# A change to a kernel

A Trainium2 kernel in raw Bass. Each change is traced through the code before it is run; then its result is given, and at the end why.

## The inputs

From the reference program:

~~~python
D_MODEL = 2048
BATCH = 1
SEQ = 256
DEPTH = 2
DEC_BATCH = 8
DEC_SEQ = 4
PAST_LEN = 2048
PAGE_SIZE = 128
N_MIXERS = 2
N_A_LAYERS = (DEPTH + 1) // 2
N_B_LAYERS = DEPTH // 2
A_HEADS = 8
A_DK = D_MODEL // (2 * A_HEADS)
A_DV = D_MODEL // A_HEADS
A_CHUNK = 64
B_EXPAND = 2
B_DINNER = B_EXPAND * D_MODEL
B_HEADDIM = 64
B_HEADS = B_DINNER // B_HEADDIM
B_GROUPS = 8
B_DSTATE = 128
B_DCONV = 4
B_CONV_DIM = B_DINNER + 2 * B_GROUPS * B_DSTATE
B_CHUNK = 128
D_FF = 5632
FFN_CONV = 3
EPS = 1e-6
kernel_name = 'hybrid_mlstm_mamba2_convffn_step'
F32 = jnp.float32
_drawn_inputs = setup_inputs
def setup_inputs(seed: int = 0) -> dict:
    key = jax.random.key(seed)
    ks = iter(jax.random.split(key, 48))
    def nrm(shape, scale):
        return scale * jax.random.normal(next(ks), shape, F32)
    a_cols = 2 * A_HEADS * A_DK + 2 * A_HEADS * A_DV + 2 * A_HEADS
    b_cols = B_DINNER + B_CONV_DIM + B_HEADS
    i_bias = nrm((N_A_LAYERS, A_HEADS), 0.1)
    f_bias = jnp.linspace(3.0, 6.0, A_HEADS, dtype=F32)[None] + nrm((N_A_LAYERS, A_HEADS), 0.1)
    dt0 = jnp.exp(jax.random.uniform(next(ks), (N_B_LAYERS, B_HEADS), F32, math.log(1e-3), math.log(1e-1)))
    b_dt_bias = dt0 + jnp.log(-jnp.expm1(-dt0))
    b_A_log = jnp.log(jax.random.uniform(next(ks), (N_B_LAYERS, B_HEADS), F32, 1.0, 16.0))
    return {
        'x_prompt': nrm((BATCH, SEQ, D_MODEL), 1.0),
        'x_sample': nrm((DEC_BATCH, DEC_SEQ, D_MODEL), 1.0),
        'state_mlstm_C': nrm((N_A_LAYERS, DEC_BATCH, A_HEADS, A_DK, A_DV), 0.3),
        'state_mlstm_n': nrm((N_A_LAYERS, DEC_BATCH, A_HEADS, A_DK), 0.3),
        'state_mlstm_m': nrm((N_A_LAYERS, DEC_BATCH, A_HEADS), 1.0),
        'state_ssm': nrm((N_B_LAYERS, DEC_BATCH, B_HEADS, B_HEADDIM, B_DSTATE), 0.5),
        'state_ssm_conv': nrm((N_B_LAYERS, DEC_BATCH, B_DCONV - 1, B_CONV_DIM), 1.0),
        'state_ffn_conv': nrm((DEPTH, DEC_BATCH, FFN_CONV - 1, 2 * D_FF), 1.0),
        'norm_mix': 1.0 + nrm((DEPTH, D_MODEL), 0.05),
        'norm_ffn': 1.0 + nrm((DEPTH, D_MODEL), 0.05),
        'norm_final': 1.0 + nrm((D_MODEL,), 0.05),
        'a_w_in': nrm((N_A_LAYERS, D_MODEL, a_cols), D_MODEL ** -0.5),
        'a_b_if': jnp.concatenate([i_bias, f_bias], axis=-1),
        'a_w_out': nrm((N_A_LAYERS, A_HEADS * A_DV, D_MODEL), (A_HEADS * A_DV) ** -0.5),
        'b_w_in': nrm((N_B_LAYERS, D_MODEL, b_cols), D_MODEL ** -0.5),
        'b_conv_w': nrm((N_B_LAYERS, B_DCONV, B_CONV_DIM), B_DCONV ** -0.5),
        'b_conv_b': nrm((N_B_LAYERS, B_CONV_DIM), 0.02),
        'b_dt_bias': b_dt_bias,
        'b_A_log': b_A_log,
        'b_D': 1.0 + nrm((N_B_LAYERS, B_HEADS), 0.1),
        'b_norm_w': 1.0 + nrm((N_B_LAYERS, B_DINNER), 0.05),
        'b_w_out': nrm((N_B_LAYERS, B_DINNER, D_MODEL), B_DINNER ** -0.5),
        'f_w_up': nrm((DEPTH, D_MODEL, 2 * D_FF), D_MODEL ** -0.5),
        'f_conv_w': nrm((DEPTH, FFN_CONV, 2 * D_FF), FFN_CONV ** -0.5),
        'f_conv_b': nrm((DEPTH, 2 * D_FF), 0.02),
        'f_w_down': nrm((DEPTH, D_FF, D_MODEL), D_FF ** -0.5),
    }
def setup_inputs(seed=0):
    import zlib
    import numpy as np
    out = dict(_drawn_inputs(seed))
    spreads = {}
    factors = {'f_conv_b': 3.875}
    for name, (base, spread) in spreads.items():
        noise = np.random.default_rng([zlib.crc32(name.encode()), seed]).standard_normal(out[name].shape)
        drawn = base * np.exp(spread * noise) if base else spread * noise
        out[name] = __import__('jax').numpy.asarray(drawn.astype(out[name].dtype))
    for name, factor in factors.items():
        out[name] = (out[name] * factor).astype(out[name].dtype)
    return out
~~~

## The kernel

This version passes the check below. Parts that the changes do not touch are left out, as marked.

~~~python
from contextlib import ExitStack
import numpy as np
import concourse.bass as bass
from concourse import mybir
F32 = mybir.dt.float32
F32R = mybir.dt.float32r
ACT = mybir.ActivationFunctionType
ALU = mybir.AluOpType
P = 128
D_MODEL = 2048
KT = D_MODEL // P
TP, NB, SL = 256, 8, 4
TS = NB * SL
T = TP + TS
A_HEADS, A_DK, A_DV = 8, 128, 256
# ... lines 16 to 59 left out
class Count:
    def __init__(self, base, *terms):
        self.base, self.terms = base, terms
    def plus(self, n):
        return Count(self.base + n, *self.terms)
    def times(self, n):
        return Count(self.base * n, *[(r, s * n) for r, s in self.terms])
# ... lines 67 to 73 left out
    def value(self):
# ... lines 75 to 78 left out
def wait(eng, sem, count):
    if isinstance(count, int):
        count = Count(count)
    if count.base <= 0:
        return
    eng.wait_ge(sem, count.value)
# ... lines 85 to 98 left out
def trunk(nc, d, o):
    with ExitStack() as ctx:
        def sb(name, shape, dt=F32, stack=ctx):
            return stack.enter_context(nc.sbuf_tensor(name, shape, dt))
# ... lines 103 to 127 left out
        with ExitStack() as st:
            ones = sb("ones", [P, P], F32, st)
            seg_drop = sb("seg_drop", [8, T], F32, st)
            a_small = sb("a_small", [8, 2 + NB], F32, st)
            a_out_hi = sb("a_out_hi", [P, KT, T], F32R, st)
            a_out_lo = sb("a_out_lo", [P, KT, T], F32R, st)
            a_io = sb("a_io", [P, 2, 6, T], F32, st)
            a_c = sb("a_c", [P, 2, NB, A_DV], F32, st)
            a_cp = sb("a_cp", [P, A_DV], F32, st)
            a_n = sb("a_n", [P, A_HEADS, NB], F32, st)
            a_nnew = sb("a_nnew", [P, A_HEADS, 1 + NB], F32, st)
            a_mnew = sb("a_mnew", [8, 1 + NB], F32, st)
            a_rows = sb("a_rows", [P, 9, T], F32, st)
            a_pick = sb("a_pick", [P, 8], F32, st)
            a_two = sb("a_two", [P, 2, T + TS], F32R, st)
            a_acol = sb("a_acol", [P, 8, 3], F32, st)
            a_wcol = sb("a_wcol", [P, 8, 3], F32, st)
            a_sel = sb("a_sel", [P, P], F32R, st)
            a_dec = sb("a_dec", [P, SC], F32, st)
# ... lines 147 to 155 stand in the diff
        with ExitStack() as st:
            act_hi = sb("act_hi", [P, FH, T], F32R, st)
            act_lo = sb("act_lo", [P, FH, T], F32R, st)
            f_old = sb("f_old", [P, 2 * FT, NB * 2], F32, st)
            f_new = sb("f_new", [P, 2 * FT, (1 + NB) * 2], F32, st)
            f_pad = sb("f_pad", [P, 4, FP], F32, st)
            f_u = sb("f_u", [P, 4, FP], F32, st)
            f_act = sb("f_act", [P, 2, T], F32, st)
        BP = 3 + TP + NB * (3 + SL)
        with ExitStack() as st:
            b_out_hi = sb("b_out_hi", [P, KT, T], F32R, st)
            b_out_lo = sb("b_out_lo", [P, KT, T], F32R, st)
            b_io = sb("b_io", [P, 2, 10, T], F32, st)
            b_sT = sb("b_sT", [P, NB, P], F32, st)
            b_s = sb("b_s", [P, NB, P], F32, st)
            b_sp = sb("b_sp", [P, P], F32, st)
            b_old = sb("b_old", [P, 6, NB * 3], F32, st)
            b_new = sb("b_new", [P, 6, (1 + NB) * 3], F32, st)
            b_pad = sb("b_pad", [P, 2, BP], F32, st)
            b_u = sb("b_u", [P, BP], F32, st)
            b_rows = sb("b_rows", [P, 3, T], F32, st)
            b_nac2 = sb("b_nac2", [P, T], F32R, st)
            b_amp = sb("b_amp", [64, 1], F32, st)
            b_fade = sb("b_fade", [P, 32, NB], F32, st)
            b_eas = sb("b_eas", [P, 64], F32, st)
            b_nac = sb("b_nac", [P, B_GROUPS, 3, 8], F32, st)
            b_dtc = sb("b_dtc", [P, B_GROUPS, 3, 8], F32, st)
            b_end = sb("b_end", [P, B_GROUPS, 3, 8], F32, st)
            b_sel = sb("b_sel", [P, 2, P], F32R, st)
# ... lines 185 to 193 stand in the diff
        a_qm = a_rows[:, 0, :].rearrange("p (b x) -> p b x", x=TS + SL)
        a_qm_of = [a_rows[:, 0, TS * b:TS * (b + 1)] for b in range(NB)]
        a_ys = a_rows[:, 1, 0:A_DV]
        a_nq = a_sum[:, P:P + TS]
        b_tmp = b_xdt[0:64, 0:2, 0:T]
        b_ea4 = b_xdt[0:64, 0, 0:P].rearrange("p (j t) -> p j t", j=4)
        b_spread = b_xdt[0:64, 1, 0:64 * NB]
        b_cm = b_rows[:, 1, :].rearrange("p (b x) -> p b x", x=TS + SL)
        b_cm_of = [b_rows[:, 1, TS * b:TS * (b + 1)] for b in range(NB)]
        b_ys = b_rows[:, 2, 0:P]
        b_th = work[:, :, :].rearrange("p a t -> p (a t)")[:, 0:BP]
        ps = ctx.enter_context(nc.psum_tensor("ps", [P, 8, 512], F32))
        M0, M1, M2, M3 = 4, 5, 6, 7
        raw_landed = [sem("raw_landed0"), sem("raw_landed1")]
        w_high, w_low, front_done, chunk_done, proj_taken, res_added = map(sem, (
            "w_high", "w_low", "front_done", "chunk_done", "proj_taken", "res_added"))
        consts_in, norm_w_in, y_weighted, y_ready, y_stored = map(sem, (
            "consts_in", "norm_w_in", "y_weighted", "y_ready", "y_stored"))
        x_in = [sem(f"x_in{n}") for n in range(4)]
# ... lines 213 to 242 left out
        gb_faded, gb_spread, b_cmr, b_yraw, b_ysr, b_gsum = map(sem, (
            "gb_faded", "gb_spread", "b_cmr", "b_yraw", "b_ysr", "b_gsum"))
        b_yst, b_decayed, b_sadd, b_spr, b_yg, b_gsq, b_gms, b_groot, b_gn, b_ghi, b_glo = map(sem, (
            "b_yst", "b_decayed", "b_sadd", "b_spr", "b_yg", "b_gsq", "b_gms", "b_groot", "b_gn", "b_ghi",
            "b_glo"))
        b_s_in, b_sT_in, b_s_out, b_sp_out, b_steps, b_xhigh, b_xlow, b_blow = map(sem, (
            "b_s_in", "b_sT_in", "b_s_out", "b_sp_out", "b_steps", "b_xhigh", "b_xlow", "b_blow"))
# ... lines 250 to 261 left out
        def _(sp):
# ... lines 263 to 299 left out
            def b_in(u, c):
                for j, t in enumerate(B_SLOTS):
                    load(c.plus(j), d["wb_in"][u.times(10).plus(t).value], CH)
            def b_out(part, c):
                with sp.Fori(0, C_PART // 2) as i:
                    for j in range(2):
                        load(c.plus(j).add(i, 2), d["wb_out"][part.times(C_PART).plus(j).add(i, 2).value], CH)
# ... lines 307 to 325 left out
        def _(pe):
# ... lines 327 to 344 left out
            def mm(out, lhs, rhs, start=True, stop=True):
                return nc.tensor.matmul(out, lhs, rhs, start=start, stop=stop, skip_group_check=True)
# ... lines 347 to 349 left out
            def norm(k):
                wait(pe, sq_added, KT * (k + 1))
                mm(ps[:, M0, 0:T], mean_mat[:], sumsq[:]).then_inc(mean_ready, 1)
            def first_project(c, bank, k):
                gemm(c, bank, hn_hi, hn_lo, range(KT), each=lambda t: wait(pe, hn_lo_ready, k * KT + t + 1))
            def score_blocks(bank, keys, queries):
                mm(ps[:, bank, 0:TP], keys[:, 0:P], queries[:, 0:TP])
                mm(ps[:, bank, TP:TP + P], keys[:, P:TP], queries[:, P:TP])
                return mm(ps[0:TS, bank, TP + P:SC], keys[:, TP:T], queries[:, TP:T])
# ... lines 359 to 370 left out
            def a_mix(u, p, j):
                q, k, v0, v1 = (a_io[:, p, n, :] for n in range(4))
                if j == 0:
# ... lines 374 to 378 left out
                    mm(ps[:, M1, 0:T + TS], a_sel[:], a_two[:, 0, :]).then_inc(a_scores, 1)
                    turn_blocks(M2, k)
                    turn_blocks(M3, v0).then_inc(a_kv0, 1)
                if j == 1:
# ... lines 383 to 385 left out
                    mm(ps[:, M3, 0:T], a_sel[:], a_two[:, 1, 0:T]).then_inc(a_v1, 1)
                if j == 2:
# ... lines 388 to 390 left out
                    for b in range(NB):
                        g = b % 4
                        m = mm(ps[TS * g:TS * (g + 1), M3, 0:A_DV], a_qm_of[b], a_c[:, p, b, :], b < 4, b >= 4)
                    m.then_inc(a_yraw, 1)
                    for e in range(2):
                        ec = slice(e * P, (e + 1) * P)
                        mm(ps[:, M0 + e, 0:TP], a_vt[:, 0, ec], a_prob[:, 0:TP], True, False)
                        mm(ps[:, M0 + e, P:TP], a_vt[:, 1, ec], a_prob[:, TP:TP + P], False, False)
                        mm(ps[:, M0 + e, TP:T], a_vt[:, 2, ec], a_prob[:, TP + P:SC], False, False)
                    wait(pe, a_summed, u.plus(1))
                    mm(ps[:, M2, 0:P], ones[:], a_prob[:, 0:P])
                    mm(ps[:, M2, P:T], ones[:], a_sum[:])
                    wait(pe, a_ysr, u.plus(1))
                    for e in range(2):
                        m = mm(ps[:, M0 + e, TP:T], a_ys[:, e * P:(e + 1) * P], fold[:], False, True)
                    m.then_inc(a_num, 1)
                if j == 3:
                    wait(pe, a_htmp, u.plus(1).times(2))
                    wait(pe, a_vmask, u.plus(1))
                    mm(ps[:, M3, 0:A_DV + 1], a_kw[:, 0, :], a_vt[:, 0, :], True, False)
                    mm(ps[:, M3, 0:A_DV + 1], a_kw[:, 1, :], a_vt[:, 1, :], False, True)
                    mm(ps[:, M3, A_DV + 1:A_DV + 1 + NB], a_kw[:, 2, :], in_batch[:])
                    for n in range(3):
                        mm(ps[:, M0 + n, :], a_k3[:], a_vm[:, 2 * n:2 * n + 2, :]).then_inc(a_cupd, 1)
                if j == 4:
                    wait(pe, a_cadd, u.times(4).plus(1))
                    mm(ps[:, M0, :], a_k3[:], a_vm[:, 6:8, :]).then_inc(a_cupd, 1)
# ... lines 418 to 484 left out
                    pe.sem_inc(pe_passed, 1)
                    down_four(h, 0, FIRST_DOWN)
                    with pe.Fori(0, KT // 4 - 1) as i:
                        down_four(h, i + 1, DOWN)
                up_four(0, 0, True)
                half(0, 1)
                half(1, 0)
            ffn(0, C_F0, N_F0, EA_F0, ED_F0, 1)
            first_project(Count(C_BGATE), (N_BIN - 1) % 4, 2)
            norm(2)
            def gate_columns_b():
                pe.wait_ge(gb_rows, 1)
                for n, row in enumerate((0, 1, 2)):
                    for b in range(3):
                        w = P if b < 2 else TS
                        m = nc.tensor.transpose(ps[0:w, M1 if n < 2 else M2, 192 * (n % 2) + 64 * b:192 * (n % 2) + 64 * b + 64],
                                                b_rows[0:64, row, b * P:b * P + w], ident[0:64, 0:64])
                pe.wait_ge(gb_faded, 1)
# ... lines 503 to 508 stand in the diff
                    wait(pe, b_silu, u.plus(1).times(6))
                    wait(pe, b_groot, u)
                    wait(pe, b_ysr, u.times(4))
                    wait(pe, b_sadd, u.times(8))
                    wait(pe, b_spr, u.times(4))
                    score_blocks(M0, bT, cT)
                    turn_blocks(M1, bT)
                    for k in range(4):
                        turn(ps[:, M2, k * P:(k + 1) * P], b_io[:, p, 2 + k, 0:P])
                        m = turn(ps[:, M3, k * P:(k + 1) * P], b_io[:, p, 2 + k, P:TP])
                    m.then_inc(b_cbx, 1)
                if j in (1, 3, 5, 7):
                    k = (j - 1) // 2
                    if j == 1:
                        wait(pe, b_xt_out, u.plus(1))
                        for n in range(4):
                            m = turn(ps[0:TS, M2, n * P:(n + 1) * P], b_io[:, p, 2 + n, TP:T])
                        m.then_inc(b_xs, 1)
                        wait(pe, b_cbx_out, u.plus(1))
                    else:
                        wait(pe, b_sadd, u.times(8).plus(2 * k))
# ... lines 530 to 542 stand in the diff
                    wait(pe, b_xs_out, u.plus(1))
                    wait(pe, b_yg, u.times(4).plus(k))
                    wait(pe, b_ysr, u.times(4).plus(k + 1))
                    halves = [(slice(64 * e, 64 * (e + 1)), slice(k * P + 64 * e, k * P + 64 * (e + 1))) for e in range(2)]
                    for e, (rows, hc) in enumerate(halves):
                        mm(ps[rows, M2, 0:TP], b_xdt[:, 0, hc], b_dec[:, e, 0:TP], True, False)
                    for e, (rows, hc) in enumerate(halves):
# ... lines 550 to 555 stand in the diff
                    wait(pe, b_spr, u.times(4).plus(k))
                    for half in range(2):
                        mm(ps[:, M0 + half, :], b_x3[:], b_bm[:, 4 * half:4 * half + 4, :])
                    mm(ps[:, M3, 0:P], b_xw[:, 0, :], b_bt[:, 0, :], True, False)
                    mm(ps[:, M3, 0:P], b_xw[:, 1, :], b_bt[:, 1, :], False, True).then_inc(b_yst, 1)
                if j == 9:
                    wait(pe, b_gsum, u.plus(1).times(2))
                    wait(pe, b_yg, u.plus(1).times(4))
                    mm(ps[:, M2, 0:T], mean_mat[:], b_io[:, p, 2, :], True, False)
                    wait(pe, b_gsq, u.plus(1).times(4))
                    mm(ps[:, M2, 0:T], mean_mat[:], b_io[:, p, 5, :], False, True).then_inc(b_gms, 1)
            def b_group(u, p, c, mixed, outs=None):
                for j in range(10):
                    if outs is not None:
                        wait(pe, proj_taken, u.times(10).plus(EA_BIN + j - 1))
                        gemm(c.plus(in_place(p, j)), 2 + j % 2, hn_hi, hn_lo, range(KT))
                        if j == 1:
                            wait(pe, proj_taken, u.times(10).plus(EA_BIN))
                        if with_out(p, j):
# ... lines 575 to 625 left out
            mm(ps[:, M0, 0:T], mean_mat[:], sumsq[:], True, False)
            wait(pe, squared, 5 * KT)
            mm(ps[:, M0, 0:T], mean_mat[:], work[:, 1, :], False, True).then_inc(mean_ready, 1)
        @block.scalar
        def _(act):
# ... lines 631 to 648 left out
            def new_tile(buf, t, added, sq, k):
                wait(act, res_added, added)
                wait(act, sq_added, sq.plus(-1))
                A(work[:, buf, :], x[:, t.value, :], ACT.Square).then_inc(squared, 1)
                if k == 4:
                    at = t.value
                    w = norm_w[:, 4, at:at + 1] if isinstance(at, int) else norm_w[:, 4, bass.ds(at, 1)]
                    A(x[:, at, :], x[:, at, :], ACT.Copy, scale=w).then_inc(y_weighted, 1)
                elif k is not None:
                    input_high(k, t.value)
# ... lines 659 to 734 left out
            def a_mix(u, p, j):
                h = u.value
                if j == 1:
# ... lines 738 to 744 left out
                    for n in range(2):
                        A(a_k3[n * TS:(n + 1) * TS, :], ps[0:TS, M2, 2 * P:3 * P], ACT.Copy, scale=a_wcol[0:TS, h, 2:3])
                    for n in (0, 2):
                        A(a_v3[n * TS:(n + 1) * TS, 0:P], ps[0:TS, M3, 2 * P:3 * P], ACT.Copy)
                    A(a_vt[:, 0:2, 0:P], ps[:, M3, 0:2 * P].rearrange("p (b e) -> p b e", b=2), ACT.Copy)
                    A(a_vt[0:TS, 2, 0:P], ps[0:TS, M3, 2 * P:3 * P], ACT.Copy).then_inc(a_kv0_tok, 1)
                    wait(act, a_dlog, u.plus(1))
                    A(a_dec[:], a_dec[:], ACT.Exp, scale=-1.0).then_inc(a_dexp, 1)
                if j == 2:
# ... lines 754 to 757 left out
                    for n in (0, 2):
                        A(a_v3[n * TS:(n + 1) * TS, P:2 * P], ps[0:TS, M2, 2 * P:3 * P], ACT.Copy)
                    A(a_em[:], ps[:, M3, 0:T], ACT.Exp, scale=-1.0).then_inc(a_v1_tok, 1)
                if j == 3:
                    for e in range(2):
                        wait(act, a_htmp, u.times(2).plus(e + 1))
                        A(a_out_hi[:, u.times(2).plus(e).value, :], a_h[:, e, :], ACT.Copy).then_inc(a_hhi, 1)
                if j == 4:
                    wait(act, a_cupd, u.times(4).plus(1))
                    wait(act, a_cp_out, u.times(16))
                    A(a_nnew[:, h, 0:1], ps[:, M3, A_DV:A_DV + 1], ACT.Copy)
                    A(a_cp[:], ps[:, M3, 0:A_DV], ACT.Copy).then_inc(a_cp_ready, 1)
# ... lines 770 to 791 left out
            def ffn(layer, c0, ea0, ed0, k):
                first = 2 * FT * layer
                def half(h):
                    last = layer == 1 and h == 1
                    def pair(i, par, first_pair=False):
                        m = Count(first // 2 + par).add(h, FH).add(i, 2)
                        for j in range(2):
# ... lines 799 to 811 left out
                            w = lambda tap: f_conv[:, layer, n.value, tap:tap + 1]
# ... lines 813 to 815 left out
                        A(act_hi[:, Count(par).add(i, 2).value, :], f_act[:, par, :], ACT.Copy).then_inc(f_ahi, 1)
# ... lines 817 to 829 left out
            def gates_b(j):
# ... lines 831 to 839 left out
                if j == 6:
# ... lines 841 to 843 left out
                    A(b_ea4, b_rows[0:64, 0, TP:T].unsqueeze(1).to_broadcast([64, 4, TS]), ACT.Exp,
                      scale=-1.0).then_inc(gb_faded, 1)
            def gate_columns_b():
# ... lines 847 to 854 left out
                for e in range(2):
                    rows = slice(64 * e, 64 * (e + 1))
                    m = A(b_fade[rows, :, :], ps[rows, M3, :].rearrange("p (m e b) -> p e m b", e=2, b=NB)[:, e, :, :],
# ... lines 858 to 860 left out
            def b_first_tap(u, p, slot):
# ... lines 862 to 864 left out
                if j < 6:
                    wait(act, b_silu, n)
                    w = lambda tap: b_conv[:, n.value, tap:tap + 1]
# ... lines 868 to 878 left out
            def samples_high(n):
                wait(act, b_xwr, n.plus(1))
                A(b_x3[0:TS, :], b_xw[0:TS, 2, :], ACT.Copy)
                A(b_x3[TS:2 * TS, :], b_xw[0:TS, 2, :], ACT.Copy).then_inc(b_xhigh, 1)
            def b_mix(u, p, j):
                if j == 1:
# ... lines 885 to 891 left out
                    for n in (0, 2):
                        A(b_b3[n * TS:(n + 1) * TS, :], ps[0:TS, M1, 2 * P:3 * P], ACT.Copy)
                    A(b_bt[0:TS, 2, :], ps[0:TS, M1, 2 * P:3 * P], ACT.Copy).then_inc(b_cbx_out, 1)
                if j in (2, 4, 6, 8):
                    k = (j - 2) // 2
                    n = u.times(4).plus(k)
                    wait(act, b_yraw, n.plus(1))
                    wait(act, b_yst, n.times(2))
                    for e in range(2):
                        head = n.times(2).plus(e).value
                        col = slice(head, head + 1) if isinstance(head, int) else bass.ds(head, 1)
                        m = A(b_ys[:, 64 * e:64 * (e + 1)], ps[:, M3, P + 64 * e:P + 64 * (e + 1)], ACT.Copy, scale=b_eas[:, col])
# ... lines 904 to 908 left out
                if j in (3, 5, 7, 9):
# ... lines 910 to 913 left out
                    A(b_sp[:], ps[:, M3, 0:P], ACT.Copy).then_inc(b_spr, 1)
# ... lines 915 to 963 left out
        def _(dve):
            own = Own(dve, dve_own)
            V = nc.vector
            STT, TT, TS_ = V.scalar_tensor_tensor, V.tensor_tensor, V.tensor_scalar
# ... lines 968 to 979 left out
            def norm(k, between=None):
# ... lines 981 to 983 left out
                V.reciprocal(rstd[:], rstd[:]).then_inc(rstd_ready, 1)
                wait(dve, rstd_ready, k + 1)
            def input_low(k, t):
                wait(dve, hn_hi_ready, t.plus(KT * k + 1))
                t = t.value
                w = norm_w[:, k, t:t + 1] if isinstance(t, int) else norm_w[:, k, bass.ds(t, 1)]
                STT(hn_lo[:, t, :], x[:, t, :], w, hn_hi[:, t, :].bitcast(F32), ALU.mult, ALU.subtract).then_inc(hn_lo_ready, 1)
            def down(c0, n0, last=False, k=None):
                def four(i, tail, order=DOWN):
                    for n, (j, q) in enumerate(order):
                        ahead = tail and j == 3
                        if q == 1:
                            wait(dve, chunk_done, c0.plus(n + 1).add(i, 8))
                            t = Count(j).add(i, 4).value
# ... lines 998 to 1006 left out
            def out_chunk(c, n0, m, t, k=None, then=None):
                front(c.plus(2))
                wait(dve, chunk_done, c.plus(1))
                for e in range(2):
                    xt = x[:, t.plus(e).value, :]
# ... lines 1012 to 1024 left out
                cols = slice(n * PART, (n + 1) * PART)
                TT(w_lo[:, c, cols], w_raw[:, c, cols], w_hi[:, c, cols].bitcast(F32),
                   ALU.subtract).then_inc(w_low if n % 2 else part_low, 1)
            for n in range(4):
                split_part(0, n)
                if n == 0:
                    dve.wait_ge(norm_w_in, 16)
                for t in range(4 * n, 4 * n + 4):
                    input_low(0, Count(t))
            for n in range(4):
                split_part(1, n)
            split(Count(2))
            dve.wait_ge(consts_in, N_CONSTS)
            own.link(TT(fold[:], ident[:, 0:TS], ident[:, TS:2 * TS], ALU.add))
            own.link(TT(fold[:], fold[:], ident[:, 2 * TS:3 * TS], ALU.add))
            TT(fold[:], fold[:], ident[:, 3 * TS:P], ALU.add)
            TT(a_pick[:], ident[:, 0:8], ident[:, TS:TS + 8], ALU.add).then_inc(picks_ready, 1)
            V.memset(in_batch[3 * TS:P, :], 0.0)
            V.memset(a_vt[:, 2, 0:A_DV], 0.0)
# ... lines 1044 to 1049 stand in the diff
            m0 = a_small[:, 2:2 + NB]
            def gates(j):
                if j == 0:
                    dve.wait_ge(ga_exp, 1)
                    TS_(row(2), row(3), 1.0, None, ALU.add).then_inc(ga_onep, 1)
                    dve.wait_ge(ga_onep, 1)
                    own.link(TS_(row(5), row(2), -1.0, None, ALU.add))
                    own.link(TT(row(5), row(3), row(5), ALU.subtract))
                    own.link(V.reciprocal(row(6), row(2)))
                    own.link(TT(row(5), row(5), row(6), ALU.mult))
                if j == 1:
                    dve.wait_ge(ga_ln, 1)
                    own.link(TT(row(4), row(4), row(5), ALU.add))
                    own.link(STT(row(1), row(1), 0.0, row(4), ALU.min, ALU.subtract))
                    own.link(V.tensor_tensor_scan(row(3), seg_keep[0:8, :], row(1), 0.0, ALU.mult, ALU.add))
                    own.link(TT(row(4), row(0), row(3), ALU.subtract))
                if j == 5:
                    dve.wait_ge(ga_high, 2)
                    high = a_two[0:8].bitcast(F32)
# ... lines 1069 to 1071 left out
                if j == 2:
                    own.link(V.tensor_copy(row(2), row(4)))
                    own.mark(TS_(a_rows[0:8, 2, 0:1], a_rows[0:8, 4, 0:1], 0.0, None, ALU.max))
                    own.link(TT(packed(row(2))[:, :, 0], packed(row(4))[:, :, 0], m0, ALU.max))
                    own.link(V.tensor_tensor_scan(row(5), seg_drop[:], row(2), 0.0, ALU.add, ALU.max))
                    own.link(TT(row(7), row(3), row(5), ALU.add))
                    TS_(a_rows[0:8, 6, 0:TP], a_rows[0:8, 4, 0:TP], a_rows[0:8, 5, TP - 1:TP], None, ALU.subtract)
                    m_end = packed(row(5))[:, :, SL - 1:SL].to_broadcast([8, NB, SL])
                    TT(packed(row(6)), packed(row(4)), m_end, ALU.subtract)
                    TT(packed(row(8)), m0.unsqueeze(2).to_broadcast([8, NB, SL]), packed(row(5)), ALU.subtract)
                    V.tensor_copy(a_mnew[:, 0:1], a_rows[0:8, 7, TP - 1:TP])
                    V.tensor_copy(a_mnew[:, 1:], packed(row(7))[:, :, SL - 1]).then_inc(ga_logs, 1)
# ... lines 1084 to 1087 left out
            def a_mix(u, p, j):
                h = u.value
                q = a_io[:, p, 0, TP:T]
                if j == 1:
# ... lines 1092 to 1097 left out
                    a_link(u, 1, V.tensor_copy(a_wi[:], ps[:, M1, T:T + TS]))
                    by_batch = lambda t: t.rearrange("p (b l) -> p b l", l=SL)
                    a_link(u, 2, TT(a_qm[:, :, 0:SL], by_batch(q), by_batch(a_wi[:]), ALU.mult))
                    TT(by_batch(a_nq), a_qm[:, :, 0:SL], a_n[:, h, :].unsqueeze(2).to_broadcast([P, NB, SL]), ALU.mult)
# ... lines 1102 to 1107 left out
                if j == 2:
                    wait(dve, a_v1_tok, u.plus(1))
                    TT(a_k3[2 * TS:3 * TS, :], a_kw[0:TS, 2, :], a_k3[0:TS, :].bitcast(F32), ALU.subtract)
                    TT(a_v3[TS:2 * TS, :], a_vt[0:TS, 2, 0:A_DV], a_v3[0:TS, :].bitcast(F32), ALU.subtract).then_inc(a_klow, 1)
                    wait(dve, a_otanh, u.times(2).plus(2))
                    a_link(u, 3, TS_(a_io[:, p, 4:6, :], a_io[:, p, 4:6, :], 0.5, 0.5, ALU.mult, ALU.add))
                if j == 3:
# ... lines 1115 to 1118 left out
                    a_link(u, 6, V.reciprocal(a_em[:], a_em[:]))
                    a_link(u, 7, TT(a_io[:, p, 4:6, :], a_io[:, p, 4:6, :], a_em[:].unsqueeze(1).to_broadcast([P, 2, T]), ALU.mult))
                    for e in range(2):
                        TT(a_h[:, e, :], ps[:, M0 + e, 0:T], a_io[:, p, 4 + e, :], ALU.mult).then_inc(a_htmp, 1)
                    for e in range(2):
                        n = u.times(2).plus(e)
                        wait(dve, a_hhi, n.plus(1))
                        TT(a_out_lo[:, n.value, :], a_h[:, e, :], a_out_hi[:, n.value, :].bitcast(F32),
                           ALU.subtract).then_inc(a_hlo, 1)
                last_step = a_wi[:].rearrange("p (b l) -> p b l", l=SL)[:, :, SL - 1]
                def c_add(n):
                    wait(dve, a_cupd, u.times(4).plus(n + 1))
                    for e in range(2):
                        b = 2 * n + e
                        m = STT(a_c[:, p, b, :], a_c[:, p, b, :], a_wi[:, SL * b + SL - 1:SL * (b + 1)],
                                ps[:, M0 + n % 3, e * A_DV:(e + 1) * A_DV], ALU.mult, ALU.add)
                    m.then_inc(a_cadd, 1)
                if j == 4:
# ... lines 1137 to 1139 left out
                    TT(a_nnew[:, h, 1:1 + NB], a_nnew[:, h, 1:1 + NB], ps[:, M3, A_DV + 1:A_DV + 1 + NB], ALU.add)
# ... lines 1141 to 1144 left out
            def a_evict(u):
                wait(dve, a_yraw, u.plus(1))
                V.tensor_copy(a_ys, ps[:, M3, 0:A_DV]).then_inc(a_ysr, 1)
# ... lines 1148 to 1180 left out
            own.link(V.memset(a_rows[:, 0, :], 0.0))
# ... lines 1182 to 1190 left out
            def ffn(layer, c0, n0, ea0, k):
# ... lines 1192 to 1197 left out
                else:
                    dve.wait_ge(b_s_out, 16 * 32)
                    dve.wait_ge(b_sp_out, 16 * 32)
                    dve.wait_ge(b_new_out, 16 * B_GROUPS)
                for s in range(4):
                    V.memset(f_pad[:, s, 0:2], 0.0).then_inc(f_conved, 1)
                def half(h):
                    last = layer == 1 and h == 1
                    def pair(i, par, first_pair=False):
                        m = Count(first // 2 + par).add(h, FH).add(i, 2)
                        for j in range(2):
# ... lines 1209 to 1230 left out
                            w = lambda tap: f_conv[:, layer, n.value, tap:tap + 1]
# ... lines 1232 to 1235 left out
                                ALU.add).then_inc(f_conved, 1)
                        wait(dve, f_silu, m.plus(1))
                        wait(dve, f_conved, m.times(2).plus(2 + 4 * (layer + 1)))
                        TT(prod[:, 0:TP], prod[:, 0:TP], v[:, 0:TP], ALU.mult)
                        TT(packed(prod), packed(prod), f_samples(v)[:, :, 0:SL], ALU.mult).then_inc(f_prod, 1)
                        wait(dve, f_ahi, m.plus(1))
                        t = Count(par).add(i, 2).value
                        TT(act_lo[:, t, :], f_act[:, par, :], act_hi[:, t, :].bitcast(F32), ALU.subtract).then_inc(f_alo, 1)
                    if h == 0:
                        pair(0, 0, True)
                        pair(0, 1)
                    with dve.Fori(0, FH // 2 - (h == 0)) as i:
                        for par in range(2):
                            pair(i + 1 if h == 0 else i, par)
                    down(Count(c0 + 2 * FH).add(h, C_FHALF), n0 + 2 * FH, last, 2 if layer == 0 and h == 1 else None)
                half(0)
                half(1)
            ffn(0, C_F0, N_F0, EA_F0, 1)
            dve.wait_ge(f_new_out, 16)
# ... lines 1255 to 1260 stand in the diff
            split(Count(C_BGATE + 2))
            norm(2)
            TT(b_rows[0:64, 1, :], ps[0:64, (N_BIN - 1) % 4, 0:T], rstd[0:64, :], ALU.mult).then_inc(proj_taken, 1)
            brow = lambda n: b_rows[0:64, n, :] if n < 3 else b_tmp[:, n - 3, :]
            def gates_b(j):
                if j == 3:
                    dve.wait_ge(gb_exp, 1)
                    TS_(brow(3), brow(2), 1.0, None, ALU.add).then_inc(gb_onep, 1)
                    dve.wait_ge(gb_onep, 1)
                    own.link(TS_(brow(0), brow(3), -1.0, None, ALU.add))
                    own.link(TT(brow(0), brow(2), brow(0), ALU.subtract))
                    own.link(V.reciprocal(brow(2), brow(3)))
                    own.link(TT(brow(0), brow(0), brow(2), ALU.mult))
                if j == 4:
                    dve.wait_ge(gb_ln, 1)
                    own.link(TT(brow(4), brow(4), brow(0), ALU.add))
                    own.link(STT(brow(1), brow(1), 0.0, brow(4), ALU.max, ALU.add))
                    own.link(TS_(brow(4), brow(1), b_amp[:], None, ALU.mult))
                    own.link(V.tensor_tensor_scan(brow(0), seg_keep[:], brow(4), 0.0, ALU.mult, ALU.add))
                if j == 7:
# ... lines 1281 to 1283 left out
                    TT(b_spread.rearrange("p (h b) -> p h b", b=NB), head_ident[0:64, :].unsqueeze(2).to_broadcast([64, 64, NB]),
                       b_ea4[:, 0, SL - 1:TS:SL].unsqueeze(1).to_broadcast([64, 64, NB]), ALU.mult).then_inc(gb_spread, 1)
                if j == 5:
                    own.link(TS_(b_rows[0:64, 2, 0:TP], b_rows[0:64, 0, 0:TP], -1.0, b_rows[0:64, 0, TP - 1:TP], ALU.mult, ALU.add))
                    end = packed(brow(0))[:, :, SL - 1:SL].to_broadcast([64, NB, SL])
# ... lines 1289 to 1299 left out
            def b_post(u, p, slot):
                j = B_SLOTS[slot]
                n = u.times(6).plus(j)
                if j < 6:
                    wait(dve, proj_taken, u.times(10).plus(EA_BIN + slot + 1))
                    pad, out = b_pad[:, j % 2, :], b_u[:, 0:BP - 3]
                    w = lambda tap: b_conv[:, n.value, tap:tap + 1]
# ... lines 1307 to 1329 left out
            def b_mix(u, p, j):
                uv = u.value
                if j == 1:
# ... lines 1333 to 1335 left out
                    V.tensor_copy(b_cm[:, :, 0:SL], packed(b_io[:, p, 1, :])).then_inc(b_cmr, 1)
                    TT(heads(b_xdt[:, 0, :]), heads(ps[:, M2, :]), b_dtc[:, uv, 0, :].unsqueeze(2).to_broadcast([P, 8, 64]), ALU.mult)
                    TT(heads(b_xdt[:, 1, :]), heads(ps[:, M3, :]), b_dtc[:, uv, 1, :].unsqueeze(2).to_broadcast([P, 8, 64]),
                       ALU.mult).then_inc(b_xt_out, 1)
                    wait(dve, b_cbx_out, u.plus(1))
                    TT(b_b3[TS:2 * TS, :], b_bt[0:TS, 2, :], b_b3[0:TS, :].bitcast(F32), ALU.subtract).then_inc(b_blow, 1)
                if j == 2:
                    wait(dve, b_xs, u.plus(1))
                    TT(heads(b_xdt[0:TS, 2, :]), heads(ps[0:TS, M2, :]),
                       b_dtc[0:TS, uv, 2, :].unsqueeze(2).to_broadcast([TS, 8, 64]), ALU.mult).then_inc(b_xs_out, 1)
# ... lines 1346 to 1357 left out
            def samples_low(n):
                wait(dve, b_xhigh, n.plus(1))
                TT(b_x3[2 * TS:3 * TS, :], b_xw[0:TS, 2, :], b_x3[0:TS, :].bitcast(F32), ALU.subtract).then_inc(b_xlow, 1)
            def b_weights(u, j):
                if j in (2, 4, 6, 8):
# ... lines 1363 to 1365 left out
                    TT(b_dec[:], b_dec[:], b_cb[:].unsqueeze(1).to_broadcast([P, 2, SC]), ALU.mult).then_inc(b_wts, 1)
                    if j == 2:
                        samples_low(n)
            def b_outputs(u, p, j):
                if j in (3, 5, 7, 9):
# ... lines 1371 to 1374 left out
                    b_link(u, k + 1, STT(y, b_io[:, p, 2 + k, :], b_skip[:, n.value, 0:1], ps[:, M2, 0:T], ALU.mult, ALU.add))
# ... lines 1376 to 1379 left out
                    for half in range(2):
                        s = b_s[:, 4 * half:4 * half + 4, :]
# ... lines 1382 to 1384 left out
            def b_norm_root(u):
                wait(dve, b_groot, u.plus(1))
                b_link(u, 5, V.reciprocal(b_r[:], b_r[:]))
            def b_norm_scale(u, p, tiles=range(4)):
                for k in tiles:
                    tile = b_io[:, p, 6 + k, :]
                    STT(tile, tile, b_normw[:, u.times(4).plus(k).value, 0:1], b_r[:], ALU.mult, ALU.mult).then_inc(b_gn, 1)
# ... lines 1392 to 1397 left out
            def b_group(u, p, c, mixed, outs=None):
# ... lines 1399 to 1427 left out
                if mixed is None:
                    dve.wait_ge(gb_done, 1)
                    own.link(V.memset(b_rows[:, 1, :], 0.0))
# ... lines 1431 to 1457 left out
            for first, last in Y_PARTS:
                t = slice(first, last)
                wait(dve, y_weighted, last)
                TT(x[:, t, :], x[:, t, :], rstd[:].unsqueeze(1).to_broadcast([P, last - first, T]),
                   ALU.mult).then_inc(y_ready, 1)
        @block.gpsimd
        def _(pool):
            G = nc.gpsimd
            own = Own(pool, pool_own)
            G.memset(eps[:], EPS).then_inc(eps_ready, 1)
            def until(sem, count):
                wait(pool, sem, count)
                if isinstance(count, Count) and count.terms:
                    pool.sem_inc(pool_passed, 1)
            def add_square(r, square):
                until(squared, r.plus(1))
                until(sq_added, r)
                G.tensor_tensor(sumsq[:], sumsq[:], square, ALU.add).then_inc(sq_added, 1)
            def residual(norms, sq0, used=None, layer=None, tiles=KT):
                until(mean_ready, norms)
                if used is not None:
                    until(*used)
# ... lines 1480 to 1482 left out
                own.link(G.memset(sumsq[:], 0.0))
# ... lines 1484 to 1488 left out
            def mixed_out(layer):
                if layer == 0:
# ... lines 1491 to 1494 left out
                    until(a_hlo, Count(2 * A_HEADS))
                else:
                    pool.wait_ge(b_s_out, 16 * 32)
                    pool.wait_ge(b_sp_out, 16 * 32)
                    pool.wait_ge(b_new_out, 16 * B_GROUPS)
            own.link(G.memset(sumsq[:], 0.0))
            for t in range(KT):
                if t < POOL_SQUARES:
                    pool.wait_ge(x_in[t // 4], 16)
                    wait(pool, sq_added, t)
                    G.tensor_tensor(rstd[:], x[:, t, :], x[:, t, :], ALU.mult).then_inc(squared, 1)
                add_square(Count(t), rstd[:] if t < POOL_SQUARES else work[:, t % 2, :])
            pool.dma_start(a_c[:, 0, :, :], d["a_c"][0]).then_inc(a_c_in[0], 16)
            pool.wait_ge(consts_in, N_CONSTS)
            pool.wait_ge(picks_ready, 1)
            def a_mix(u, p, j):
                if j == 0:
                    until(a_v1, u)
                    G.tensor_copy(a_sel[:], a_pick[:, bass.ds(u.value, 1)].to_broadcast([P, P])).then_inc(a_sel_ready, 1)
                if j == 1 and not (u.base == A_HEADS - 1 and not u.terms):
                    nxt = u.plus(1)
                    until(a_c_out[1 - p], nxt.half().times(16))
                    pool.dma_start(a_c[:, 1 - p, :, :], d["a_c"][nxt.value]).then_inc(a_c_in[1 - p], 16)
                if j == 2:
# ... lines 1519 to 1525 stand in the diff
                    pool.dma_start(o["C_s"][u.value], a_c[:, p, :, :]).then_inc(a_c_out[p], 16)
                    until(a_cp_ready, u.plus(1))
                    pool.dma_start(o["C_p"][u.value], a_cp[:]).then_inc(a_cp_out, 16)
            def head(u, p):
                for j in range(6):
                    a_mix(u, p, j)
            head(Count(0), 0)
            with pool.Fori(0, 3) as i:
                for n in range(2):
                    head(Count(1 + n, (i, 2)), 1 - n)
            head(Count(7), 1)
            pool.dma_start(o["n"], a_nnew[:]).then_inc(a_nm_out, 16)
            pool.dma_start(o["m"], a_mnew[:]).then_inc(a_nm_out, 16)
            residual(1, Count(KT), (a_htmp, Count(2 * A_HEADS)), 0)
            def ffn(layer, k):
                first = 2 * FT * layer
                pool.wait_ge(f_old_in, 16 * (layer + 1))
                def half(h):
                    with pool.Fori(0, FH // 2) as i:
                        for s in range(4):
                            n = Count(s).add(h, 2 * FH).add(i, 4)
                            until(f_conved, n.plus(first + 1 + 4 * layer))
                            pad = f_samples(f_pad[:, s, :])
                            G.tensor_copy(pad[:, :, 0:2], f_old[:, n.value, :].rearrange("p (b k) -> p b k", k=2)).then_inc(f_prefix, 1)
                            until(f_tap0, n.plus(first + 1))
                            G.tensor_copy(f_new[:, n.value, 0:2], f_pad[:, s, TP:TP + 2])
                            G.tensor_copy(f_new[:, n.value, 2:].rearrange("p (b k) -> p b k", k=2),
# ... lines 1553 to 1560 left out
            until(mean_ready, 3)
            def load_state(n):
                pool.dma_start(b_sT[:], d["b_sT"][n.value]).then_inc(b_sT_in, 16)
            def b_fill(u, j):
                n = u.times(6).plus(j)
                if j == 0:
                    until(b_old_in, u.plus(1).times(16))
                until(b_conved, n.plus(1))
                G.tensor_copy(b_samples(b_pad[:, j % 2, :])[:, :, 0:3],
                              b_old[:, j, :].rearrange("p (b k) -> p b k", k=3)).then_inc(b_prefix, 1)
            def b_post(u, p, j):
# ... lines 1572 to 1575 left out
                if j == 0:
                    until(b_new_out, u.times(16))
                until(b_tap0, n.plus(1))
                G.tensor_copy(b_new[:, j, 0:3], b_pad[:, j % 2, TP:TP + 3])
                G.tensor_copy(b_new[:, j, 3:].rearrange("p (b k) -> p b k", k=3), pad[:, :, SL:SL + 3]).then_inc(b_kept, 1)
                if j == 5:
                    until(b_prefix, n.plus(1))
                    if u.base < B_GROUPS - 1:
                        pool.dma_start(b_old[:], d["b_old"][u.plus(1).value]).then_inc(b_old_in, 16)
                    until(b_kept, n.plus(1))
                    pool.dma_start(o["bconv"][u.value], b_new[:]).then_inc(b_new_out, 16)
            def b_first(u, j):
                if j in (1, 2, 4, 6):
                    k = j // 2
                    n, uv, ch = u.times(4).plus(k), u.value, slice(k * P, (k + 1) * P)
                    until(b_xs_out, u.plus(1))
                    until(b_yst, n.times(2))
                    for b in range(3):
                        w = P if b < 2 else TS
                        m = G.tensor_tensor(b_xw[0:w, b, :].rearrange("p (h e) -> p h e", e=64),
                                            b_xdt[0:w, b, ch].rearrange("p (h e) -> p h e", e=64),
                                            b_end[0:w, uv, b, 2 * k:2 * k + 2].unsqueeze(2).to_broadcast([w, 2, 64]), ALU.mult)
                    m.then_inc(b_xwr, 1)
# ... lines 1599 to 1609 stand in the diff
                    until(b_rowsr, n)
                    G.tensor_copy(b_sel[:], head_ident[:, bass.ds(u.times(8).plus(2 * k).value, 2)].unsqueeze(2)
                                  .to_broadcast([P, 2, P])).then_inc(b_selr, 1)
                if j == 0:
                    select(0)
# ... lines 1615 to 1621 stand in the diff
                    n = u.times(4).plus(k)
                    if k < 3:
                        select(k + 1)
                    until(b_s_in, n.plus(1).times(16))
                    dec = b_fade[:, n.value, :].unsqueeze(2).to_broadcast([P, NB, P])
                    G.tensor_tensor(b_s[:], b_s[:], dec, ALU.mult).then_inc(b_decayed, 1)
                if j in (3, 5, 7, 9):
                    k = (j - 3) // 2
                    n = u.times(4).plus(k)
                    until(b_sadd, n.plus(1).times(2))
                    pool.dma_start(o["ssm_s"][n.value], b_s[:]).then_inc(b_s_out, 16)
                    if k in (1, 2):
                        until(b_gsq, n.plus(1))
                        until(b_gsum, u.times(2).plus(k - 1))
                        G.tensor_tensor(b_io[:, p, 2, :], b_io[:, p, 2, :], b_io[:, p, 2 + k, :], ALU.add).then_inc(b_gsum, 1)
                    until(b_spr, n.plus(1))
                    pool.dma_start(o["ssm_p"][n.value], b_sp[:]).then_inc(b_sp_out, 16)
            def b_group(u, p, mixed):
                if mixed is not None:
# ... lines 1641 to 1668 left out
def kernel(**inputs):
# ... lines 1670 to 1717 left out
    ins = {
# ... lines 1719 to 1737 left out
        "b_sT": ssm.transpose(1, 3, 0, 2),
        "b_s": ssm.transpose(1, 2, 0, 3),
# ... lines 1740 to 1750 left out
    outs = {"y": (P, KT, T), "C_s": (A_HEADS, P, NB, A_DV), "C_p": (A_HEADS, P, A_DV), "n": (P, A_HEADS, 1 + NB),
# ... lines 1752 to 1773 left out
~~~

## The check

Each version is built for the chip and then run in the instruction-level simulator with its race detector on. The run must end, and the outputs must be finite and agree with the reference within bounds. A version can fail by a data race, a semaphore race, a deadlock, NaN or inf, wrong values, a read of memory that it has not written, or a refusal by the build. The simulator fills memory that was never written with NaN and refuses most reads of bytes that still belong to an earlier tile. The race detector takes semaphore waits and drains, with what follows from them, as order. Queue order serves between TensorE's matmuls and transposes, except in the row-tile case below; on another engine it does not order a compute instruction's write after an earlier compute instruction's read, whatever the distance. It also counts as data races, when nothing orders them, two engines on one PSUM bank and 32-partition quadrant, reads included; two matmuls from different row tiles of one tiling mode into one bank and quadrant; and two Pool instructions in which different Q7 cores both read or both write the same 16 partitions, the cores being counted from each operand's start partition. A wait on an engine's compute instruction covers its earlier compute instructions. Most reads of SBUF or PSUM bytes last written under another tensor's name are refused, padding included.

## Change 1, to the kernel above

~~~diff
--- before.py
+++ after.py
@@ -147,9 +147,9 @@
             a_prob = sb("a_prob", [P, SC], F32, st)
             a_kw = sb("a_kw", [P, 3, P], F32, st)
             a_vt = sb("a_vt", [P, 3, A_DV + 1], F32, st)
-            a_k3 = sb("a_k3", [3 * TS, P], F32R, st)
+            a_k3 = sb("a_k3", [P, P], F32R, st)
             a_v3 = sb("a_v3", [3 * TS, A_DV], F32R, st)
-            a_vm = sb("a_vm", [3 * TS, NB, A_DV], F32R, st)
+            a_vm = sb("a_vm", [P, NB, A_DV], F32R, st)
             a_wi = sb("a_wi", [P, TS], F32, st)
             a_sum = sb("a_sum", [P, P + TS], F32, st)
         FP = 2 + TP + NB * (2 + SL)
@@ -185,9 +185,9 @@
             b_cb = sb("b_cb", [P, SC], F32, st)
             b_dec = sb("b_dec", [P, 2, SC], F32, st)
             b_bt = sb("b_bt", [P, 3, P], F32, st)
-            b_x3 = sb("b_x3", [3 * TS, P], F32R, st)
+            b_x3 = sb("b_x3", [P, P], F32R, st)
             b_b3 = sb("b_b3", [3 * TS, P], F32R, st)
-            b_bm = sb("b_bm", [3 * TS, NB, P], F32R, st)
+            b_bm = sb("b_bm", [P, NB, P], F32R, st)
             b_xdt = sb("b_xdt", [P, 3, 4 * P], F32, st)
             b_xw = sb("b_xw", [P, 3, P], F32, st)
         a_h, a_em, b_r = work, sumsq, sumsq
@@ -503,6 +503,13 @@
                 nc.tensor.transpose(ps[:, M2, 192:256], b_xdt[0:64, 0, 0:P], ident[0:64, 0:64])
                 pe.wait_ge(gb_spread, 1)
                 mm(ps[:, M3, :], mean_mat[0:64, :], b_spread).then_inc(gb_turned, 1)
+            def b_carried(u, k):
+                wait(pe, b_spr, u.times(4).plus(k))
+                wait(pe, b_sT_in, u.times(4).plus(k + 1).times(16))
+                for b in range(NB):
+                    g = b % 4
+                    m = mm(ps[TS * g:TS * (g + 1), M3, P:2 * P], b_cm_of[b], b_sT[:, b, :], b < 4, b >= 4)
+                m.then_inc(b_yraw, 1)
             def b_mix(u, p, j):
                 bT, cT = b_io[:, p, 0, :], b_io[:, p, 1, :]
                 if j == 0:
@@ -530,13 +537,9 @@
                     wait(pe, b_selr, u.times(4).plus(k + 1))
                     mm(ps[:, M0, 0:T], b_sel[:, 0, :], b_nac2[:])
                     mm(ps[:, M1, 0:T], b_sel[:, 1, :], b_nac2[:]).then_inc(b_rowsr, 1)
-                    wait(pe, b_cmr, u.plus(1))
-                    wait(pe, b_spr, u.times(4).plus(k))
-                    wait(pe, b_sT_in, u.times(4).plus(k + 1).times(16))
-                    for b in range(NB):
-                        g = b % 4
-                        m = mm(ps[TS * g:TS * (g + 1), M3, P:2 * P], b_cm_of[b], b_sT[:, b, :], b < 4, b >= 4)
-                    m.then_inc(b_yraw, 1)
+                    if j == 1:
+                        wait(pe, b_cmr, u.plus(1))
+                        b_carried(u, 0)
                 if j in (2, 4, 6, 8):
                     k = (j - 2) // 2
                     wait(pe, b_wts, u.times(4).plus(k + 1))
@@ -550,6 +553,8 @@
                         mm(ps[rows, M2, P:TP], b_xdt[:, 1, hc], b_dec[:, e, TP:TP + P], False, False)
                     for e, (rows, hc) in enumerate(halves):
                         mm(ps[rows, M2, TP:T], b_xdt[:, 2, hc], b_dec[:, e, TP + P:SC], False, False)
+                    if k < 3:
+                        b_carried(u, k + 1)
                     mm(ps[:, M2, TP:T], b_ys, fold[:], False, True).then_inc(b_yst, 1)
                     wait(pe, b_xlow, u.times(4).plus(k + 1))
                     wait(pe, b_bmask, u.plus(1))
@@ -1044,6 +1049,8 @@
             V.memset(a_vt[:, :, A_DV:A_DV + 1], 1.0)
             V.memset(a_dec[:], 0.0)
             V.memset(a_prob[:, TP + P:SC], 0.0)
+            V.memset(a_k3[3 * TS:P, :].bitcast(F32), 0.0)
+            V.memset(a_vm[3 * TS:P, :, :].bitcast(F32), 0.0)
             V.memset(a_kw[:, 2, :], 0.0).then_inc(a_padded, 1)
             V.memset(a_two[:].bitcast(F32), 0.0).then_inc(ga_high, 1)
             row = lambda n: a_rows[0:8, n, :]
@@ -1255,6 +1262,8 @@
             wait(dve, mean_ready, 3)
             for s in range(2):
                 V.memset(b_pad[:, s, 0:3], 0.0).then_inc(b_conved, 1)
+            V.memset(b_x3[3 * TS:P, :].bitcast(F32), 0.0)
+            V.memset(b_bm[3 * TS:P, :, :].bitcast(F32), 0.0)
             V.memset(b_cb[:], 0.0)
             V.memset(b_dec[:], 0.0)
             V.memset(b_xdt[:, 2, :], 0.0)
@@ -1519,7 +1528,7 @@
                     until(a_v1_tok, u.plus(1))
                     until(a_cupd, u.times(4))
                     until(a_klow, u.plus(1))
-                    G.tensor_tensor(a_vm[:], a_v3[:].bitcast(F32).unsqueeze(1).to_broadcast([3 * TS, NB, A_DV]),
+                    G.tensor_tensor(a_vm[0:3 * TS], a_v3[:].bitcast(F32).unsqueeze(1).to_broadcast([3 * TS, NB, A_DV]),
                                     in_batch[0:3 * TS, :].unsqueeze(2).to_broadcast([3 * TS, NB, A_DV]), ALU.mult).then_inc(a_vmask, 1)
                 if j == 5:
                     until(a_cadd, u.plus(1).times(4))
@@ -1599,11 +1608,11 @@
                 if j in (1, 3, 5, 7):
                     k = (j - 1) // 2
                     n = u.times(4).plus(k)
-                    until(b_s_out, n.times(16))
-                    pool.dma_start(b_s[:], d["b_s"][n.value]).then_inc(b_s_in, 16)
                     if not (u.base == B_GROUPS - 1 and k == 3):
                         until(b_yraw, n.plus(1))
                         load_state(n.plus(1))
+                    until(b_s_out, n.times(16))
+                    pool.dma_start(b_s[:], d["b_s"][n.value]).then_inc(b_s_in, 16)
             def b_mix(u, p, j):
                 def select(k):
                     n = u.times(4).plus(k)
@@ -1615,7 +1624,7 @@
                 if j == 1:
                     until(b_cbx_out, u.plus(1))
                     until(b_blow, u.plus(1))
-                    G.tensor_tensor(b_bm[:], b_b3[:].bitcast(F32).unsqueeze(1).to_broadcast([3 * TS, NB, P]),
+                    G.tensor_tensor(b_bm[0:3 * TS], b_b3[:].bitcast(F32).unsqueeze(1).to_broadcast([3 * TS, NB, P]),
                                     in_batch[0:3 * TS, :].unsqueeze(2).to_broadcast([3 * TS, NB, P]), ALU.mult).then_inc(b_bmask, 1)
                 if j in (2, 4, 6, 8):
                     k = (j - 2) // 2
~~~

### Trace

1. The hunks in order.
 - Allocations A: `a_k3` goes from 96 to 128 partitions at 512 B, `a_vm` the same at 8192 B.
 - Allocations B: `b_x3` (512 B) and `b_bm` (4096 B) go to 128 partitions.
 - PE: new helper `b_carried(u, k)`, with waits on `b_spr` and `b_sT_in`, eight matmuls into bank M3=7 columns 128:256, and an increment of `b_yraw`.
 - PE, odd j: the inline block is replaced by `b_carried(u, 0)`, at j=1 only, with the `b_cmr` wait.
 - PE, even j: `b_carried(u, k + 1)` for k<3, placed before the fold matmul and the state product.
 - DVE: memsets of `a_k3`, `a_vm` rows 96:128.
 - DVE: memsets of `b_x3`, `b_bm` rows 96:128.
 - Pool: the `a_vm` write is narrowed to rows 0:96.
 - Pool `b_first`: `load_state` now precedes the `b_s` load.
 - Pool: the `b_bm` write is narrowed to rows 0:96.

2. Space. Does the widening cost bytes? Free-dimension bytes are unchanged. A partition holds the same 512, 8192, 512 and 4096 B as before, and a tensor with fewer partitions already reserves its bytes on all 128. No growth.

3. Phase A padding. The product `mm(ps[:, M0 + n, :], a_k3[:], a_vm[:, 2 * n:2 * n + 2, :])` now reads K=128. Rows 0:32 and 32:64 of `a_k3` come from ACT, 64:96 from DVE, 96:128 from the memset. In `a_vm`, rows 0:96 come from Pool and 96:128 from the memset over all 8 batches and 256 columns. Is the memset ordered before PE? PE does `wait(pe, a_htmp, u.plus(1).times(2))`, whose increments are DVE instructions issued long after the memsets, and a wait on an instruction covers its earlier ones. Zero times zero adds nothing. The memsets start at partition 96 and cover 32 partitions. They go through `.bitcast(F32)`, the same form as the adjacent `V.memset(a_two[:].bitcast(F32), 0.0)` on an F32R tensor. Closed.

4. The narrowed Pool writes. `a_vm[0:3 * TS]` is [96, 8, 256], matching both broadcasts; `b_bm[0:3 * TS]` is [96, 8, 128], also matching. The padding is never overwritten. Closed.

5. Phase B padding and reused memory. Do the new memsets hit bytes that another engine still uses? Summing the printed allocations of each scope gives `b_x3` near offset 89360 and `b_bm` near 90384 to 94480. The FFN scope ends near 74752, so it does not reach them. In phase A those bytes belong to `a_vt` (88908 to 91992), `a_k3`, `a_v3` and the start of `a_vm`. On partitions 96:128 their last readers are PE matmuls. The memsets follow `wait(dve, mean_ready, 3)`, a PE increment after the whole first layer, so they are ordered. `b_x3` and `b_bm` are read by the state product after `b_xlow`, a later DVE increment. The names match. Closed.

6. Pool reorder in `b_first`. For n=0, `until(b_yraw, 1)` now stands before the first `b_s` load. `b_yraw` reaches 1 through `b_carried(u, 0)` at PE j=1. That call needs `b_cmr`, `b_spr` ≥ 0 (no wait is emitted for count 0), `b_sT_in` ≥ 16, and the PE waits ahead of it. None of the printed ones for u=0, j=1 (`b_xt_out`, `b_cbx_out`, `b_selr`) needs `b_s`. The reorder does not block the first trip. For n=1 Pool needs `b_yraw` ≥ 2, so the state load now depends on where PE raises the second count.

7. PE at j=2, u=0, k=0. The order of issue is: the waits on `b_wts` ≥ 1, `b_xs_out`, `b_ysr` ≥ 1; the matmuls into M2; then, since k<3, `b_carried(0, 1)`; then the fold matmul with `b_yst`→1; then waits on `b_xlow` and `b_bmask`; then the state product into `ps[:, M3, 0:P]` with `b_yst`→2.
 Inside `b_carried(0, 1)` the first line is `wait(pe, b_spr, u.times(4).plus(k))` with k=1, which is `b_spr` ≥ 1.

8. Who raises `b_spr` to 1? The printed increment is in ACT's `b_mix`, in the branch for j in (3, 5, 7, 9): `A(b_sp[:], ps[:, M3, 0:P], ACT.Copy).then_inc(b_spr, 1)`. It runs once per k. The counts agree elsewhere: PE at j=0 waits for `u.times(4)`, and Pool stores `b_sp` for head pair n after `until(b_spr, n.plus(1))`. So count 1 means that the state product of pair 0 has been copied out of M3.

9. Could that copy run without the product? It reads what `mm(ps[:, M3, 0:P], b_xw[:, 0, :], b_bt[:, 0, :], True, False)` and its partner write. Its own waits are in lines 910-913, left out. The version before the change passes a race detector, so the copy must be ordered after that product by some wait. The product's own increment is the second `b_yst`; any other route also starts from a PE increment on the product or on something issued after it. All of these stand after `b_carried(0, 1)` in PE's stream. The exact wait does not matter.

10. Was the old wait satisfiable? In the old code pair 1's carried matmuls stood at j=3 with `b_spr` ≥ 1, after the product of pair 0 issued at the end of j=2. ACT could copy and PE proceed. The move takes the block ahead of that product but keeps the count. The nearby wait `wait(pe, b_spr, u.times(4).plus(k))` with k=0 asks for 0 at the same point; the moved one asks for 1.

11. The cycle. PE blocks on `b_spr` ≥ 1 before issuing pair 0's state product. ACT's copy waits for that product. PE executes its stream in order, so the product never issues. Pool cannot help: with `b_yraw` at 1 it can issue `load_state(1)` and the `b_s` load, but neither increments `b_spr`. DVE's state add waits for the product as well.

12. Later trips have the same shape. For u=3, k=1, `b_carried(3, 2)` asks for `b_spr` ≥ 14, while only pairs 0 to 12 have had their product issued, so at most 13 is reachable. For u=7, k=2 it asks for 31 with 30 reachable. None is reached, since u=0 already stops.

13. Other effects of the move. Overwriting M3 columns 128:256 is covered for pair 0's values by `b_ysr` ≥ 1, since ACT has then copied `b_ys`. The later start of the state product clears the bank's written bits after the carried sums are complete, and the data stays. `b_sT_in` ≥ 32 is met by `load_state(1)`. The row-tile layout is unchanged. These raise no earlier fault.

14. Weighing. Phase A and the first FFN run as before, the padded products with zeros. In the first B group, at j=2, PE waits for a count that only its own later matmuls can enable. This holds on every schedule and comes before any output of the B layer. The padding and the Pool reorder are clean. The forecast is a deadlock on `b_spr`.

Verdict before the run: it deadlocks (chance of passing: 3 in 100).

### Result

The version deadlocked.

~~~text
DeadlockException: Deadlock detected!
simulate(): machine quiescent with 16 timeline(s) still parked — deadlock:
  core 0 I-15305: parked on SemWait { wait: SyncWait { sync_type: semaphore, id: 230, ant_name: Some("b_yst"), wait_mode: sem_ge_imm, wait_value: Some(2), wait_reg: None }, receive_overhead_ns: 8 }
  core 0 I-19481: parked on SemWait { wait: SyncWait { sync_type: semaphore, id: 230, ant_name: Some("b_yst"), wait_mode: sem_ge_imm, wait_value: Some(1), wait_reg: None }, receive_overhead_ns: 7 }
  core 0 I-22964: parked on SemWait { wait: SyncWait { sync_type: semaphore, id: 230, ant_name: Some("b_yst"), wait_mode: sem_ge_imm, wait_value: Some(2), wait_reg: None }, receive_overhead_ns: 35 }
[cut]
~~~

## Trying a fix

Steps 7 to 11 found it. Three waits show, the rest is cut: two want `b_yst` at 2, one at 1. PE, parked in `b_carried(0, 1)` on `b_spr` ≥ 1, precedes both increments. The repair asks `u.times(4).plus(k)` before carrying pair k + 1.

~~~diff
--- before.py
+++ after.py
@@ -505,5 +505,4 @@
                 mm(ps[:, M3, :], mean_mat[0:64, :], b_spread).then_inc(gb_turned, 1)
             def b_carried(u, k):
-                wait(pe, b_spr, u.times(4).plus(k))
                 wait(pe, b_sT_in, u.times(4).plus(k + 1).times(16))
                 for b in range(NB):
@@ -554,4 +553,5 @@
                     for e, (rows, hc) in enumerate(halves):
                         mm(ps[rows, M2, TP:T], b_xdt[:, 2, hc], b_dec[:, e, TP + P:SC], False, False)
+                    wait(pe, b_spr, u.times(4).plus(k))
                     if k < 3:
                         b_carried(u, k + 1)
@@ -559,5 +559,4 @@
                     wait(pe, b_xlow, u.times(4).plus(k + 1))
                     wait(pe, b_bmask, u.plus(1))
-                    wait(pe, b_spr, u.times(4).plus(k))
                     for half in range(2):
                         mm(ps[:, M0 + half, :], b_x3[:], b_bm[:, 4 * half:4 * half + 4, :])
~~~

The moved wait asks only for copies of products already issued, and protects M3 from ACT's read for both carried sums and state product. The `b_spr` wait at j=0 covers `b_carried(u, 0)`. ACT's `b_ys` reads stay covered by `b_ysr`, and its next one waits for the product through `b_yst`. State loads follow `b_yraw`. The risk is a hidden race in left-out waits, or a refusal of the padding; both look small. Chance of passing: 87 in 100.

The patched version passed the check.

The run confirms that the early carried block works once its `b_spr` wait asks for the older copy; it proves no hunk alone, and the patched version was not run on a chip. The patch cures the fault and gives up nothing of the change. The wait adds little order: with the increment of `b_ysr` on ACT's `b_ys` copy, as step 13 reads the left-out lines, the `b_ysr` wait at the same place already follows that copy in ACT's stream. Calling `b_carried(u, k + 1)` after the state product would put the product ahead of the wait, but gives up the early issue; it was not run, and left-out waits of ACT could still matter.

## Why change 1 failed

A wait holds back every increment behind it in its own engine's stream, so it may not ask for a count that needs one of them. The rule comes from the code, where PE issues in order. Before the change the carried block of a later pair stood at the next odd j, behind the product whose copy it waited for. A chip would hang too (not run).

The trace in hindsight. Steps 7 to 11 decided it, and the recount of step 12 holds. Step 14 goes too far in saying that the stop comes before any output of the B layer: PE's mix of group 0 waits for all six `b_silu` of that group, and Pool's store to `o["bconv"]` for it belongs to that earlier stage and waits for nothing in the cycle. The forecast does not depend on that clause. Step 9 rested on ACT's left-out waits and inferred the copy's dependence on the product; the parked waits agree with it. PE's own wait on `b_spr` is not among the lines shown, so its place in the cycle rests on the code and on the patched run. The patched version passes with its repair confined to the `b_spr` waits: two lines are removed and one is added. In the simulator that also settles the earlier doubts closed in steps 3 to 6 and 13.

To carry over. When a block of instructions is moved ahead of a producer on the same in-order engine, recompute each wait count that it carries from what that engine has already issued at the new place, beginning with the first trip.
